# A change to a kernel

A Trainium2 kernel in Tile for eight cores. Each change is traced through the code before it is run; then its result is given, and at the end why.

## The inputs

From the reference program:

~~~python
D_MODEL = 1024
BATCH = 1
SEQ = 256
DEPTH = 1
W_MIX = 1024
N_BRANCH = 3
W_A = W_MIX
H_A = 4
DH_A = W_A // H_A
MLSTM_CHUNK = 64
QK_CONV = 4
W_B = W_MIX
CONF_K = 31
W_C = W_MIX
H_C = 8
DH_C = W_C // H_C
G_C = 2
HPG_C = H_C // G_C
KV_W = G_C * DH_C
CMP_LEN = 32
CMP_STRIDE = 16
CMP_HIDDEN = 256
SLC_LEN = 64
N_SLC = 16
WINDOW = 512
NSA_QBLOCK = 64
NEG = -1e30
IN_SPLITS = (W_A, W_A, W_A, W_A, W_A, H_A, H_A,
             W_B, W_B, W_B,
             W_C, KV_W, KV_W, KV_W, KV_W, KV_W, KV_W, 3 * H_C, W_C,
             N_BRANCH * D_MODEL)
N_IN = sum(IN_SPLITS)
F_GATE_OFFSET = 5 * W_A + H_A
kernel_name = 'hybrid_mlstm_conformer_nsa_trunk'
_first_inputs = setup_float32
_narrow_inputs = setup_float32
~~~

The reference program's inputs, by name, type and shape, before any split over the cores:

~~~text
x: bfloat16 [1, 256, 1024]
c: bfloat16 [1, 1024]
w_ada: bfloat16 [1, 1024, 3072]
b_ada: bfloat16 [1, 3072]
norm_pre: bfloat16 [1, 1024]
norm_post: bfloat16 [1, 1024]
w_in: bfloat16 [1, 1024, 14880]
b_in: bfloat16 [1, 14880]
mlstm_conv_w: bfloat16 [1, 4, 2048]
mlstm_conv_b: bfloat16 [1, 2048]
mlstm_norm: bfloat16 [1, 1024]
conf_dw_w: bfloat16 [1, 31, 1024]
conf_dw_b: bfloat16 [1, 1024]
conf_ln_g: bfloat16 [1, 1024]
conf_ln_b: bfloat16 [1, 1024]
nsa_cmp_pe: bfloat16 [1, 2, 32, 128]
nsa_cmp_w1: bfloat16 [1, 2, 4096, 256]
nsa_cmp_w2: bfloat16 [1, 2, 256, 128]
w_branch: bfloat16 [1, 3, 1024, 1024]
w_out: bfloat16 [1, 1024, 1024]
~~~

## The kernel

This version passes the check below. Lines that stand in the diff are not repeated here, as marked.

~~~python
import ml_dtypes
import numpy as np
import concourse.bass as bass
from concourse import mybir
BF = mybir.dt.bfloat16
F32 = mybir.dt.float32
OP = mybir.AluOpType
ACT = mybir.ActivationFunctionType
AX = mybir.AxisListType
GROUP = [list(range(8))]
AQ, AK, AV, AO, AZ, AI = 0, 1024, 2048, 3072, 4096, 5120
BA, BB, BZ = 5128, 6152, 7176
CQ, CKC, CKS, CG, CZ, MG = 8200, 9224, 9736, 10760, 10784, 11808
def input_shard_spec():
    eight = ("core_a", "core_b", "hbm")
    return {
        "w_ada": (None, None, eight),
        "b_ada": (None, eight),
        "w_branch": (None, None, None, eight),
        "w_out": (None, None, eight),
    }
def kernel(tc, ins, outs):
    nc = tc.nc
    ds = bass.ds
    pe, dve, act, pool, sp = nc.tensor, nc.vector, nc.scalar, nc.gpsimd, nc.sync
    import contextlib
    stack = contextlib.ExitStack()
    cst = stack.enter_context(tc.sbuf_pool(name="cst", bufs=1))
    psp = stack.enter_context(tc.psum_pool(name="psp", bufs=8))
    def sb(shape, dt, name):
# ... lines 31 to 36 stand in the diff
    gg = pid // 4
    dq = pid % 4
    w_in = ins["w_in"][0]
    b_in = ins["b_in"][0]
    wk = w_in.rearrange("(k p) n -> p k n", p=128)
    DEP = mybir.DependencyInfo(mybir.DependencyClass.Sync, mybir.DependencyReason.DATA)
    bulk = []
    def load(dst, src, eng=None):
        d = (eng or sp).dma_start(out=dst, in_=src)
        if len(bulk) >= 3:
            tc.add_manual_dep(d.ins, bulk[-3].ins.name, DEP, reason="pace")
        bulk.append(d)
    pp = np.arange(128)[:, None]
    cc = np.arange(384)[None, :]
    n15 = np.arange(15)[None, :]
    tb_bf = np.concatenate([np.eye(128), np.where(cc - 128 <= pp, 0.0, -1e30),
                            pp <= np.arange(128)[None, :], 16 * n15 + 31 <= pp, 16 * n15 + 31 <= pp + 128], 1)
# ... lines 54 to 87 stand in the diff
    MT = sb([128, 8, 256], BF, "MT")
    OSQ = sb([128, 8, 2], F32, "OSQ")
    FIN = sb([128, 2, 1024], BF, "FIN")
    shared = [ada, KV, partg, UST, YA, YB, YC, MT, OSQ, FIN]
    coll = stack.enter_context(tc.collective(replica_groups=GROUP, shared_outs=[t[:] for t in shared], sems=len(shared)))
# ... lines 93 to 100 stand in the diff
    def rows(i, n, src, eng=pool):
        eng.dma_start(out=srow[i:i + n, :], in_=src)
    def brows(lo, n, off, cols):
        return b_in[lo:lo + 1024 * n].rearrange("(j m) -> j m", m=1024)[:, ds(off, cols)]
    cw = ins["mlstm_conv_w"][0]
    cb = ins["mlstm_conv_b"][0]
    rows(33, 31, ins["conf_dw_w"][0][:, ds(pid * 128, 128)])
    rows(17, 16, cw.rearrange("t (j m) -> (t j) m", m=1024)[:, ds(hh * 256, 256)].rearrange("j (a b) -> j a b", b=128))
# ... lines 109 to 173 stand in the diff
        return colh[:, i:i + 1]
    def cq_(i):
# ... lines 176 to 187 stand in the diff
    dve.scalar_tensor_tensor(s1[:], adaf[:, 8:16], 1.0, gpre, OP.add, OP.mult)
    hT = hTp[:, :, 4:260]
    for kk in range(8):
        src = tps_[kk // 4][:, kk % 4].rearrange("p t n -> p (t n)")
        if kk % 2 == 0:
# ... lines 193 to 208 stand in the diff
    w1 = sb([128, 8, 256], BF, "w1")
    w1v = ins["nsa_cmp_w1"][0].rearrange("j (l4 li d) h -> j li d l4 h", li=4, d=128)
    load(w1[:], w1v[ds(gg, 1), ds(dq, 1)].rearrange("j li d l4 h -> (j li d) l4 h"))
    w_ak = wload("w_ak", hh * 256 + AK, 256)
    w_aq = wload("w_aq", hh * 256 + AQ, 256)
    sp.dma_start(out=brow[0:1, BR_V:BR_V + 768].rearrange("p (j m) -> p j m", m=256), in_=brows(AV, 3, hh * 256, 256).unsqueeze(0))
    w_cq = wload("w_cq", pid * 128 + CQ, 128)
    w_av = wload("w_av", hh * 256 + AV, 256)
    selall = sb([32, 30], BF, "selall")
    sp.dma_start(out=selall[:], in_=selm[:, :])
    w2 = sb([128, 2, 2, 128], BF, "w2")
    load(w2[:].rearrange("p j a d -> p (j a) d"), ins["nsa_cmp_w2"][0].rearrange("j (a p) d -> p (j a) d", p=128))
    w_bz = wload("w_bz", pid * 128 + BZ, 128)
    w_ao = wload("w_ao", hh * 256 + AO, 256)
    sp.dma_start(out=brow[0:1, BR_N:BR_N + 256], in_=ins["mlstm_norm"][0:1, ds(hh * 256, 256)])
    w_az = wload("w_az", hh * 256 + AZ, 256)
    w_cz = wload("w_cz", pid * 128 + CZ, 128)
    w_mg = [wload(f"w_mg{b}", pid * 128 + MG + 1024 * b, 128) for b in range(3)]
    w_br = [sb([128, 8, 128], BF, f"w_br{b}") for b in range(3)]
    for b in (1, 0, 2):
        wsrc = ins["w_branch"][0, b]
        if b == 0:
            load(w_br[b][:].rearrange("p (h e) n -> p h e n", e=2), wsrc.rearrange("(h p e) n -> p h e n", h=4, e=2))
        else:
            load(w_br[b][:], wsrc.rearrange("(p k) n -> p k n", k=8))
    sp.dma_start(out=brow[0:1, BR_P:BR_P + 128], in_=ins["norm_post"][0:1, ds(pid * 128, 128)])
    xs = sb([128, 2, 128], BF, "xs")
    sp.dma_start(out=xs[:], in_=xr[:, :, ds(pid * 128, 128)])
    w_o = sb([128, 8, 128], BF, "w_o")
    load(w_o[:], ins["w_out"][0].rearrange("(p k) n -> p k n", k=8))
# ... lines 239 to 252 stand in the diff
    def hall(k):
# ... lines 254 to 284 stand in the diff
        for c in range(2):
            dve.tensor_copy(XL[:, 4 * c:4 * c + 4, 15 * g:15 * g + 15].rearrange("p l n -> p n l"),
                            cpb[:, g, 4 * c:4 * c + 60].rearrange("p (n l) -> p n l", l=4))
    sg = ps([128, 2, 32])
    for t in range(2):
# ... lines 290 to 295 stand in the diff
    gf = sb([128, 2, 1], F32, "gf")
    gc = sb([128, 2, 3], F32, "gc")
    dve.tensor_copy(gi[:], sgs[:, :, ds(hh, 1)])
    dve.tensor_copy(gf[:], sgs[:, :, ds(hh + 4, 1)])
    dve.tensor_copy(gc[:], sgs[:, :, ds(pid * 3 + 8, 3)])
    gfa = sb([128, 2], F32, "gfa")
    gf2 = gf[:].rearrange("p a b -> p (a b)")
    gi2 = gi[:].rearrange("p a b -> p (a b)")
    dve.scalar_tensor_tensor(gfa[:], gf2, -1.0, gf2, OP.mult, OP.max)
    gfe = sb([128, 2], F32, "gfe")
    act.activation(gfe[:], gfa[:], ACT.Exp, scale=-1.0)
    gfl = sb([128, 2], F32, "gfl")
    act.activation(gfl[:], gfe[:], ACT.Ln, bias=1.0)
    lf = sb([128, 2], F32, "lf")
# ... lines 310 to 342 stand in the diff
    pe.matmul(B_ps[:, 1:2], lhsT=ones_f[:], rhs=lf[:, 0:1], start=False, stop=True)
    Bs = sb([128, 2], F32, "Bs")
    dve.tensor_copy(Bs[:], B_ps[:])
    ga = sb([128, 2], F32, "ga")
# ... lines 347 to 369 stand in the diff
        dve.tensor_scalar(R[:, k, :], identf, ga[:, k:k + 1], None, OP.mult)
    A_ps = ps([128, 256])
    for k in range(2):
        pe.matmul(A_ps[:, 128 * k:128 * k + 128], lhsT=ones_f[:], rhs=R[:, k, :], start=True, stop=False)
        pe.matmul(A_ps[:, 128 * k:128 * k + 128], lhsT=ident, rhs=own_neg[:, 128 * k:128 * k + 128], start=False, stop=True)
    Mx = sb([128, 1], F32, "Mx")
    dve.reduce_max(Mx[:], A_ps[:], axis=AX.X)
    negM = sb([128, 1], F32, "negM")
    dve.tensor_scalar(negM[:], Mx[:], 0.0, -1.0, OP.max, OP.mult)
    Dm = sb([128, 256], F32, "Dm")
# ... lines 380 to 400 stand in the diff
    dve.tensor_copy(KVo[:, 2:4, :], KVv[:, 2:4, ds(gg, 1), :].rearrange("p t g n -> p t (g n)"))
    sums = sb([128, 2, 3], F32, "sums")
    nmx = sb([128, 2, 3], F32, "nmx")
    pbig = {}
    for a in range(2):
        sps = ps([128, 384])
        for t in range(2):
            o = 128 * t
            n = 128 * (t + 1)
            pe.matmul(sps[:, o:o + n], lhsT=cqs[:, 128 * t:128 * t + 128], rhs=KVo[:, 2 * a, 0:n], start=True, stop=False)
            pe.matmul(sps[:, o + n - 128:o + n], lhsT=ident, rhs=cneg, start=False, stop=True)
            dve.reduce_max(nmx[:, t, 1 + a:2 + a], sps[:, o:o + n], axis=AX.X, negate=True)
            p = sb([128, 256], BF, f"pb{a}{t}")
# ... lines 414 to 435 stand in the diff
            for q in range(4):
                pe.matmul(hid_ps[:, j, m, :], lhsT=partg[:, 4 * j + q, 128 * m:128 * m + 128], rhs=sel[:],
                          start=(q == 0), stop=(q == 3))
    hx = hid_ps[:].rearrange("p j m n -> p (j m n)")
    h2 = sb([128, 60], F32, "h2")
    act.activation(h2[:], hx, ACT.Square)
    dve.tensor_scalar(h2[:], h2[:], 0.044715, 1.0, OP.mult, OP.add)
    dve.tensor_tensor(h2[:], h2[:], hx, OP.mult)
    ht = sb([128, 60], F32, "ht")
    act.activation(ht[:], h2[:], ACT.Tanh, scale=0.7978845608028654)
    hid = sb([128, 2, 2, 15], BF, "hid")
    dve.scalar_tensor_tensor(hid[:].rearrange("p j m n -> p (j m n)"), ht[:], 1.0, hx, OP.add, OP.mult)
    kcp = ps([128, 15])
    for m in range(2):
        pe.matmul(kcp[:], lhsT=w2[:, 0, m, :], rhs=hid[:, 0, m, :], start=(m == 0), stop=(m == 1))
    kcT = sb([128, 15], BF, "kcT")
    act.mul(kcT[:], kcp[:], 0.5)
# ... lines 453 to 469 stand in the diff
    dve.tensor_tensor(pce[:], pce[:], cm01, OP.mult)
    dve.tensor_reduce(sums[:, :, 0:1], pce[:], axis=AX.X, op=OP.add)
    ptp = ps([128, 2, 128], BF)
    for k in range(2):
# ... lines 474 to 485 stand in the diff
    dn = sb([128, 1], F32, "dn")
    dve.tensor_scalar(dn[:], num[:, 256:257], -1.0, emt[:], OP.mult, OP.max)
    dve.tensor_tensor(dn[:], num[:, 256:257], dn[:], OP.max)
    rinv = sb([128, 1], F32, "rinv")
    dve.reciprocal(rinv[:], dn[:])
    bst = sb([128, 6], F32, "bst")
    dve.bn_stats(bst[:], num[:, 0:256])
    mv = sb([128, 2], F32, "mv")
    dve.bn_aggr(mv[:], bst[:])
    vv = sb([128, 1], F32, "vv")
    dve.scalar_tensor_tensor(vv[:], rinv[:], rinv[:], mv[:, 1:2], OP.mult, OP.mult)
    dve.tensor_scalar(vv[:], vv[:], 1e-5, None, OP.add)
    pool.tensor_tensor(vv[:], vv[:], mhalf[:, 0:1], OP.pow)
    sr = sb([128, 1], F32, "sr")
# ... lines 500 to 538 stand in the diff
    dve.scalar_tensor_tensor(fac[:], gct[:], 1.0, sums[:], OP.add, OP.mult)
    oT = ps([128, 256])
    for t in range(2):
        dve.tensor_scalar(pc[:, t, 0:15], pce[:, t, :], fac[:, t, 0:1], None, OP.mult)
        n = 128 * (t + 1)
        for a in range(2):
            dve.tensor_scalar(pbig[a, t][:, 0:n], pbig[a, t][:, 0:n], fac[:, t, 1 + a:2 + a], None, OP.mult)
        nb = 2 * (t + 1) + 1
        tpp = ps([128, 5, 128], BF)
        srcs = []
        for a in range(2):
            for b in range(t + 1):
                srcs.append((pbig[a, t][:, 128 * b:128 * b + 128], vt[:, 2 * a + b, :]))
        srcs.append((pc[:, t, :], vc[:]))
        for i, (s, _) in enumerate(srcs):
            pe.transpose(tpp[:, i, :], s, ident)
        tps = sb([128, 5, 128], BF, f"tps{t}")
        if t == 0:
            act.copy(tps[:, 0:nb, :], tpp[:, 0:nb, :])
        else:
# ... lines 559 to 585 stand in the diff
    for e in range(2):
        pe.transpose(yap[:, e, :], ya[:, e:256:2], ident)
    yaT = sb([128, 256], BF, "yaT")
    act.copy(yaT[:], yap[:].rearrange("p e n -> p (e n)"))
    bcast(YA[:], yaT[:])
    czp = ps([128, 256])
    proj_T(czp[:], w_cz, 0, 128, hall)
    tcz = sb([128, 256], F32, "tcz")
    act.activation(tcz[:], czp[:], ACT.Tanh, bias=ch_(8), scale=0.5)
    czb = sb([128, 256], F32, "czb")
    act.activation(czb[:], czp[:], ACT.Identity, bias=cq_(8), scale=0.25)
    Gc = sb([128, 256], F32, "Gc")
    dve.scalar_tensor_tensor(Gc[:], tcz[:], 1.0, czb[:], OP.add, OP.mult)
    yc = sb([128, 256], BF, "yc")
    dve.tensor_tensor(yc[:], oT[:], Gc[:], OP.mult)
    bcast(YC[:], yc[:], **CH8)
    sgm = []
    for b in range(3):
        mp = ps([128, 256])
        proj_T(mp[:], w_mg[b], 0, 128, hall)
        tm = sb([128, 256], F32, f"tm{b}")
        act.activation(tm[:], mp[:], ACT.Tanh, bias=ch_(9 + b), scale=0.5)
        s = sb([128, 256], F32, f"sgm{b}")
        pool.tensor_scalar(s[:], tm[:], 0.5, 0.5, OP.mult, OP.add)
        sgm.append(s)
    gcol = sb([128, 1], F32, "gcol")
    dve.tensor_copy(gcol[:], adaf[:, ds(pid + 16, 1)])
    gdiag = sb([128, 128], F32, "gdiag")
    pool.tensor_scalar(gdiag[:], identf, gcol[:], None, OP.mult)
    gps = ps([128, 2, 128])
    pe.matmul(gps[:, 0, :], lhsT=ones_f[:], rhs=gdiag[:], start=True, stop=True)
    pe.matmul(gps[:, 1, :], lhsT=ones[:], rhs=brow[:, BR_P:BR_P + 128], start=True, stop=True)
    gnp0 = sb([128, 128], F32, "gnp0")
    act.copy(gnp0[:], gps[:, 0, :])
    gnp = sb([128, 128], F32, "gnp")
    dve.tensor_tensor(gnp[:], gnp0[:], gps[:, 1, :], OP.mult)
    def brhs(b, k):
        if b == 0:
            h, e = k // 2, k % 2
            return YA[:, 2 * h:2 * h + 2, 128 * e:128 * e + 128]
        return (YB if b == 1 else YC)[:, k, :]
    mt = [sb([128, 256], F32, f"mt{b}") for b in range(3)]
    for b in (1, 0, 2):
        bp = ps([128, 256])
        for k in range(8):
            pe.matmul(bp[:], lhsT=w_br[b][:, k, :], rhs=brhs(b, k), start=(k == 0), stop=(k == 7))
        dve.tensor_tensor(mt[b][:], bp[:], sgm[b][:], OP.mult)
    m01 = sb([128, 256], F32, "m01")
    pool.tensor_tensor(m01[:], mt[0][:], mt[1][:], OP.add)
    mg = sb([128, 256], BF, "mgd")
    dve.tensor_tensor(mg[:], m01[:], mt[2][:], OP.add)
    bcast(MT[:], mg[:], **CH8)
    ops = ps([128, 2, 128])
    for t in range(2):
        for k in range(8):
            pe.matmul(ops[:, t, :], lhsT=MT[:, k, 128 * t:128 * t + 128], rhs=w_o[:, k, :], start=(k == 0), stop=(k == 7))
    osq = sb([128, 2], F32, "osq")
    oj = sb([128, 2, 128], F32, "oj")
    for t in range(2):
        act.activation(oj[:, t, :], ops[:, t, :], ACT.Square, accum_out=osq[:, t:t + 1])
    bcast(OSQ[:], osq[:])
    og = sb([128, 2, 128], F32, "og")
    for t in range(2):
        dve.tensor_tensor(og[:, t, :], ops[:, t, :], gnp[:], OP.mult)
    orr = sb([128, 2], F32, "orr")
    dve.tensor_reduce(orr[:], OSQ[:].rearrange("p r t -> p t r"), axis=AX.X, op=OP.add)
    dve.tensor_scalar(orr[:], orr[:], 1.0 / 1024, 1e-6, OP.mult, OP.add)
    pool.tensor_tensor(orr[:], orr[:], mhalf[:, 0:2], OP.pow)
    fin = sb([128, 2, 128], BF, "fin")
    for t in range(2):
        dve.scalar_tensor_tensor(fin[:, t, :], og[:, t, :], orr[:, t:t + 1], xs[:, t, :], OP.mult, OP.add)
    bcast(FIN[:], fin[:], "R p t c -> S p t (R c)")
    sp.dma_start(out=outs[0][0].rearrange("(t p) f -> p t f", p=128), in_=FIN[:])
    stack.close()
~~~

## The check

Each version is built for the chip and then run in the instruction-level simulator with its race detector on. The run must end, and the outputs must be finite and agree with the reference within bounds. A version can fail by a data race, a semaphore race, a deadlock, NaN or inf, wrong values, a read of memory that it has not written, or a refusal by the build. The simulator fills memory that was never written with NaN and refuses most reads of bytes that still belong to an earlier tile. Tile gives a tile its slot at its first write; tiles of one tag take their slots in the order in which the code first writes them, while other ready work may be reordered; a deadlock over slots is found when the kernel is built.

## Change 1, to the kernel above

~~~diff
--- before.py
+++ after.py
@@ -31,6 +31,7 @@
         return cst.tile(shape, dt, name=name)
     def ps(shape, dt=F32):
         return psp.tile(shape, dt, name="ps", tag="ps")
+    stack.enter_context(tc.manual_schedule())
     pid = nc.partition_id()
     hh = pid // 2
     qh = pid % 2
@@ -54,34 +55,55 @@
     tb_bf = nc.inline_tensor(tb_bf.astype(ml_dtypes.bfloat16), name="tb_bf")
     selm = np.concatenate([np.eye(30), np.ones((1, 30)), np.zeros((1, 30))], 0)
     selm = nc.inline_tensor(selm.astype(ml_dtypes.bfloat16), name="selm")
-    sm1 = sb([19, 128], BF, "sm1")
+    smc = sb([8, 128], BF, "smc")
+    sm1 = sb([11, 128], BF, "sm1")
     tbf = sb([128, 670], BF, "tbf")
     x_sb = sb([128, 2, 1024], BF, "x_sb")
     wada = sb([128, 8, 384], BF, "wada")
     xr = ins["x"][0].rearrange("(t p) d -> p t d", p=128)
     wadak = ins["w_ada"][0].rearrange("(k p) n -> p k n", p=128)
-    sp.dma_start(out=sm1[0:8, :], in_=ins["c"][0].rearrange("(a b) -> a b", b=128))
+    sp.dma_start(out=smc[:], in_=ins["c"][0].rearrange("(a b) -> a b", b=128))
     act.dma_start(out=tbf[:, 0:128], in_=tb_bf[:, 0:128])
-    load(wada[:, 0:4, :], wadak[:, 0:4, :])
-    pool.dma_start(out=sm1[8:16, :], in_=ins["norm_pre"][0].rearrange("(a b) -> a b", b=128))
-    pool.dma_start(out=sm1[16:19, :], in_=ins["b_ada"][0].rearrange("(a b) -> a b", b=128))
-    load(wada[:, 4:8, :], wadak[:, 4:8, :])
+    sp.dma_start(out=wada[:, 0:4, :], in_=wadak[:, 0:4, :])
     act.dma_start(out=x_sb[:, 0, :], in_=xr[:, 0, :])
-    act.dma_start(out=x_sb[:, 1, :], in_=xr[:, 1, :])
+    sp.dma_start(out=x_sb[:, 1, :], in_=xr[:, 1, :])
+    sp.dma_start(out=wada[:, 4:8, :], in_=wadak[:, 4:8, :])
+    pool.dma_start(out=sm1[0:8, :], in_=ins["norm_pre"][0].rearrange("(a b) -> a b", b=128))
+    pool.dma_start(out=sm1[8:11, :], in_=ins["b_ada"][0].rearrange("(a b) -> a b", b=128))
+    ident = tbf[:, 0:128]
+    band = tbf[:, 128:512]
+    cneg = tbf[:, 256:384]
+    cm01 = tbf[:, 640:670].rearrange("p (t n) -> p t n", t=2)
     ones = sb([128, 128], BF, "ones")
     dve.memset(ones[:], 1.0)
     brow = sb([128, 1312], BF, "brow")
-    dve.memset(brow[:], 0.0)
     ones_f = sb([128, 128], F32, "ones_f")
     dve.memset(ones_f[:], 1.0)
     mhalf = sb([128, 4], F32, "mhalf")
     dve.memset(mhalf[:], -0.5)
     hTp = sb([128, 8, 260], BF, "hTp")
     dve.memset(hTp[:, :, 0:4], 0.0)
+    dve.memset(brow[:], 0.0)
+    halo = sb([128, 2], F32, "halo")
+    dve.memset(halo[:, 0:1], 0.0)
+    dve.memset(halo[:, 1:2], 1.0)
+    XL = sb([128, 8, 32], BF, "XL")
+    dve.memset(XL[:, :, 31:32], 0.0)
+    apad = sb([128, 286], BF, "apad")
+    dve.memset(apad[:, 0:30], 0.0)
+    kpre = [sb([128, 260], BF, f"kpre{a}") for a in range(2)]
+    for a in range(2):
+        dve.memset(kpre[a][:, 0:4], 0.0)
+    V = sb([128, 2, 257], BF, "V")
+    dve.memset(V[:, :, 256:257], 1.0)
+    vc = sb([128, 128], BF, "vc")
+    dve.memset(vc[:], 0.0)
+    pc = sb([128, 2, 128], BF, "pc")
+    dve.memset(pc[:], 0.0)
     ada = sb([128, 8, 3], F32, "ada")
     KV = sb([128, 8, 256], BF, "KV")
     partg = sb([32, 8, 256], BF, "partg")
-    UST = sb([128, 8, 4], F32, "UST")
+    UST = sb([128, 2, 8, 6], F32, "UST")
     YA = sb([128, 8, 256], BF, "YA")
     YB = sb([128, 8, 256], BF, "YB")
     YC = sb([128, 8, 256], BF, "YC")
@@ -93,8 +115,9 @@
     free_sems = list(coll.sems)
     def bcast(dst, src, pattern="R p f -> S p R f", **kw):
         recv = free_sems.pop(0)
-        inc = coll.remote_dma_broadcast_einops(dst, src, remote_sem=recv, repeat=pattern, **kw)
-        coll.wait_inc(recv, inc, acquire=[dst])
+        send = coll.remote_dma_broadcast_einops(dst, src, remote_sem=recv, repeat=pattern, **kw)
+        coll.wait_inc(recv, 16, acquire=[dst])
+        return send
     CH8 = dict(pattern="R (a k) t -> S (R a) k t", sizes={"k": 8})
     NR = 76
     srow = sb([NR, 128], BF, "srow")
@@ -109,65 +132,65 @@
     rows(12, 1, b_in[ds(pid * 128 + CKS, 128)].unsqueeze(0))
     rows(4, 4, brows(BA, 4, pid * 128, 128))
     rows(0, 4, brows(AQ, 2, hh * 256, 256).rearrange("j (a b) -> j a b", b=128), act)
+    rows(64, 1, ins["conf_ln_g"][0:1, ds(pid * 128, 128)], sp)
+    rows(65, 1, ins["conf_ln_b"][0:1, ds(pid * 128, 128)], sp)
+    rows(8, 4, brows(CZ, 4, pid * 128, 128), sp)
+    w_sm = sb([128, 8, 32], BF, "w_sm")
+    sp.dma_start(out=w_sm[:, :, 0:8], in_=wk[:, :, AI:AI + 8])
+    sp.dma_start(out=w_sm[:, :, 8:32], in_=wk[:, :, CG:CG + 24])
+    warm = ps([128, 128])
+    for i in range(38):
+        pe.matmul(warm[:], lhsT=ones[:], rhs=ones[:], start=True, stop=True)
+    dummy = sb([128, 1], F32, "dummy")
+    act.activation(dummy[:], mhalf[:, 0:1], ACT.Tanh)
+    pt = ps([128, 8], BF)
+    pe.transpose(pt[:], smc[:], tbf[0:8, 0:8])
+    cT = sb([128, 8], BF, "cT")
+    dve.tensor_copy(cT[:], pt[:])
+    ada_ps = ps([128, 3])
+    pts = ps([128, 11], BF)
+    pe.transpose(pts[:], sm1[:], tbf[0:11, 0:11])
+    gb = sb([128, 11], F32, "gb")
+    dve.tensor_copy(gb[:], pts[:])
+    gpre, bada = gb[:, 0:8], gb[:, 8:11]
+    ssq = sb([128, 3], F32, "ssq")
+    junk = sb([128, 1024], BF, "junk")
+    junk2 = sb([128, 1024], BF, "junk2")
+    rs = sb([128, 2], F32, "rs")
+    xn = sb([128, 2, 1024], BF, "xn")
+    act.activation(junk[:], x_sb[:, 0, :], ACT.Square, accum_out=ssq[:, 0:1])
+    dve.tensor_scalar(rs[:, 0:1], ssq[:, 0:1], 1.0 / 1024, 1e-6, OP.mult, OP.add)
+    pool.tensor_tensor(rs[:, 0:1], rs[:, 0:1], mhalf[:, 0:1], OP.pow)
+    act.activation(junk[:, 0:512], x_sb[:, 1, 0:512], ACT.Square, accum_out=ssq[:, 1:2])
+    dve.scalar_tensor_tensor(junk2[:, 0:512], x_sb[:, 1, 512:1024], 1.0, x_sb[:, 1, 512:1024], OP.mult, OP.mult, accum_out=ssq[:, 2:3])
     rows(66, 2, b_in[ds(gg * 256 + CKC, 256)].rearrange("(a b) -> a b", b=128), act)
     rows(68, 8, ins["nsa_cmp_pe"][0].rearrange("j (a b) d -> j a b d", b=4)[ds(gg, 1), :, ds(dq, 1), :].rearrange("j a b d -> (j a) (b d)"), act)
     rows(13, 4, cb.rearrange("(j m) -> j m", m=1024)[:, ds(hh * 256, 256)].rearrange("j (a b) -> j a b", b=128), act)
-    rows(64, 1, ins["conf_ln_g"][0:1, ds(pid * 128, 128)], sp)
-    rows(65, 1, ins["conf_ln_b"][0:1, ds(pid * 128, 128)], sp)
-    rows(8, 4, brows(CZ, 4, pid * 128, 128), sp)
-    def wload(name, col, n, eng=sp):
-        t = sb([128, 8, n], BF, name)
-        load(t[:], wk[:, :, ds(col, n)], eng)
-        return t
-    w_kv = wload("w_kv", pid * 128 + CKS, 128)
-    act.dma_start(out=tbf[:, 128:670], in_=tb_bf[:, 128:670])
-    w_bb = wload("w_bb", pid * 128 + BB, 128)
-    ident = tbf[:, 0:128]
-    band = tbf[:, 128:512]
-    cneg = tbf[:, 256:384]
-    cm01 = tbf[:, 640:670].rearrange("p (t n) -> p t n", t=2)
-    warm = ps([128, 128])
-    for i in range(20):
-        pe.matmul(warm[:], lhsT=ones[:], rhs=ones[:], start=True, stop=True)
-    pt = ps([128, 19], BF)
-    pe.transpose(pt[:], sm1[:], tbf[0:19, 0:19])
-    cT = sb([128, 8], BF, "cT")
-    dve.tensor_copy(cT[:], pt[:, 0:8])
-    gb = sb([128, 11], F32, "gb")
-    dve.tensor_copy(gb[:], pt[:, 8:19])
-    gpre, bada = gb[:, 0:8], gb[:, 8:11]
-    ada_ps = ps([128, 3])
+    dve.tensor_scalar(xn[:, 0, :], x_sb[:, 0, :], rs[:, 0:1], None, OP.mult)
     for j in range(3):
         for k in range(8):
             pe.matmul(ada_ps[:, j:j + 1], lhsT=wada[:, k, 128 * j:128 * j + 128], rhs=cT[:, k:k + 1],
                       start=(k == 0), stop=(k == 7))
+    dve.tensor_scalar(rs[:, 1:2], ssq[:, 1:2], ssq[:, 2:3], 1.0 / 1024, OP.add, OP.mult)
+    dve.tensor_scalar(rs[:, 1:2], rs[:, 1:2], 1e-6, None, OP.add)
     ada_s = sb([128, 3], F32, "ada_s")
-    ssq = sb([128, 2], F32, "ssq")
-    junk = sb([128, 1024], BF, "junk")
-    junk2 = sb([128, 1024], BF, "junk2")
-    act.activation(junk[:], x_sb[:, 0, :], ACT.Square, accum_out=ssq[:, 0:1])
-    dve.scalar_tensor_tensor(junk2[:], x_sb[:, 1, :], 1.0, x_sb[:, 1, :], OP.mult, OP.mult, accum_out=ssq[:, 1:2])
-    rs = sb([128, 2], F32, "rs")
-    dve.tensor_scalar(rs[:], ssq[:], 1.0 / 1024, 1e-6, OP.mult, OP.add)
-    pool.tensor_tensor(rs[:], rs[:], mhalf[:, 0:2], OP.pow)
-    dve.tensor_tensor(ada_s[:], ada_ps[:], bada, OP.add)
+    ada_add = dve.tensor_tensor(ada_s[:], ada_ps[:], bada, OP.add)
     bcast(ada[:], ada_s[:])
-    xn = sb([128, 2, 1024], BF, "xn")
-    for t in range(2):
-        dve.tensor_scalar(xn[:, t, :], x_sb[:, t, :], rs[:, t:t + 1], None, OP.mult)
-    tps_ = []
-    for k4 in range(2):
-        tp = ps([128, 4, 2, 128], BF)
-        for k in range(4):
-            for t in range(2):
-                pe.transpose(tp[:, k, t, :], xn[:, t, 128 * (4 * k4 + k):128 * (4 * k4 + k) + 128], ident)
-        tps_.append(tp)
+    pool.tensor_tensor(rs[:, 1:2], rs[:, 1:2], mhalf[:, 0:1], OP.pow)
+    tps_ = [ps([128, 4, 2, 128], BF) for k4 in range(2)]
     bt = ps([128, NR], BF)
-    pe.transpose(bt[:], srow[:], tbf[0:NR, 0:NR])
+    for t in range(2):
+        for kk in range(8):
+            pe.transpose(tps_[kk // 4][:, kk % 4, t, :], xn[:, t, 128 * kk:128 * kk + 128], ident)
+        if t == 0:
+            pe.transpose(bt[:], srow[:], tbf[0:NR, 0:NR])
     col = sb([128, NR], F32, "col")
+    colh = sb([128, NR], F32, "colh")
+    colq = sb([128, NR], F32, "colq")
+    dve.tensor_scalar(xn[:, 1, :], x_sb[:, 1, :], rs[:, 1:2], None, OP.mult)
     dve.tensor_copy(col[:], bt[:])
-    colh = sb([128, NR], F32, "colh")
     dve.tensor_scalar(colh[:], col[:], 0.5, None, OP.mult)
+    dve.tensor_scalar(colq[:], col[:], 0.25, None, OP.mult)
     def cc_(i):
         return col[:, i:i + 1]
     def ch_(i):
@@ -176,12 +199,25 @@
         return colq[:, i:i + 1]
     ddw = sb([128, 31, 128], BF, "ddw")
     dqk = sb([128, 16, 128], BF, "dqk")
-    for i in range(12):
-        dve.tensor_scalar(ddw[:, i, :], ident, ch_(33 + i), None, OP.mult)
-    for i in range(12, 20):
-        act.activation(ddw[:, i, :], ident, ACT.Copy, scale=ch_(33 + i))
-    for i in (2, 6, 10, 14, 3, 7, 11):
-        pool.tensor_scalar(dqk[:, i, :], ident, cc_(17 + i), None, OP.mult)
+    def dd(i, eng):
+        if eng is act:
+            act.activation(ddw[:, i, :], ident, ACT.Copy, scale=ch_(33 + i))
+        else:
+            eng.tensor_scalar(ddw[:, i, :], ident, ch_(33 + i), None, OP.mult)
+    def dk(i, eng):
+        if eng is act:
+            act.activation(dqk[:, i, :], ident, ACT.Copy, scale=cc_(17 + i))
+        else:
+            eng.tensor_scalar(dqk[:, i, :], ident, cc_(17 + i), None, OP.mult)
+    colb = sb([128, 8], BF, "colb")
+    dve.tensor_copy(colb[:], col[:, 68:76])
+    dve.tensor_copy(XL[:, :, 30:31], colb[:].unsqueeze(2))
+    for i in range(0, 4):
+        dd(i, act)
+    for i in range(4, 8):
+        dd(i, dve)
+    for i in range(8, 12):
+        dd(i, pool)
     adaf = ada[:].rearrange("p a b -> p (a b)")
     shift = adaf[:, 0:8]
     s1 = sb([128, 8], F32, "s1")
@@ -193,16 +229,18 @@
             act.activation(hT[:, kk, :], src, ACT.Identity, bias=shift[:, kk:kk + 1], scale=s1[:, kk:kk + 1])
         else:
             dve.tensor_scalar(hT[:, kk, :], src, s1[:, kk:kk + 1], shift[:, kk:kk + 1], OP.mult, OP.add)
-    for i in range(20, 31):
-        dve.tensor_scalar(ddw[:, i, :], ident, ch_(33 + i), None, OP.mult)
-    def brow_load(off, n, src):
-        act.dma_start(out=brow[0:1, off:off + n], in_=src)
+    def wload(name, col, n, eng=sp):
+        t = sb([128, 8, n], BF, name)
+        load(t[:], wk[:, :, ds(col, n)], eng)
+        return t
+    w_kv = sb([128, 8, 128], BF, "w_kv")
+    bulk.append(sp.dma_start(out=w_kv[:], in_=wk[:, :, ds(pid * 128 + CKS, 128)]))
+    tc.add_manual_dep(bulk[0].ins, ada_add.ins.name, DEP, reason="behind the ada exchange")
+    w_bb = wload("w_bb", pid * 128 + BB, 128)
+    w_ba = wload("w_ba", pid * 128 + BA, 128)
+    sp.dma_start(out=tbf[:, 128:670], in_=tb_bf[:, 128:670])
     BR_S, BR_V, BR_O, BR_Z, BR_N, BR_D, BR_P = 0, 32, 288, 544, 800, 1056, 1184
-    w_ba = wload("w_ba", pid * 128 + BA, 128)
     w_cmp = wload("w_cmp", gg * 256 + CKC, 256)
-    w_sm = sb([128, 8, 32], BF, "w_sm")
-    sp.dma_start(out=w_sm[:, :, 0:8], in_=wk[:, :, AI:AI + 8])
-    load(w_sm[:, :, 8:32], wk[:, :, CG:CG + 24])
     sp.dma_start(out=brow[0:1, BR_D:BR_D + 128], in_=ins["conf_dw_b"][0:1, ds(pid * 128, 128)])
     sp.dma_start(out=brow[0:1, BR_S:BR_S + 8], in_=b_in[AI:AI + 8].unsqueeze(0))
     sp.dma_start(out=brow[0:1, BR_S + 8:BR_S + 32], in_=b_in[CG:CG + 24].unsqueeze(0))
@@ -239,14 +277,11 @@
     xh = sb([128, 8, 64], BF, "xh")
     hq = sb([128, 8, 132], BF, "hq")
     own_neg = sb([128, 256], BF, "own_neg")
-    halo = sb([128, 2], F32, "halo")
     qhf = sb([128, 1], F32, "qhf")
     sel = sb([32, 15], BF, "sel")
     cmneg = sb([128, 2, 15], F32, "cmneg")
     identf = sb([128, 128], F32, "identf")
     utf = sb([128, 128], F32, "utf")
-    colb = sb([128, 8], BF, "colb")
-    colq = sb([128, NR], F32, "colq")
     def proj_T(out, w, c0, n, rhs):
         for k in range(8):
             pe.matmul(out, lhsT=w[:, k, c0:c0 + n], rhs=rhs(k), start=(k == 0), stop=(k == 7))
@@ -254,31 +289,29 @@
         return hT[:, k, :]
     kvp = ps([128, 256])
     proj_T(kvp[:], w_kv, 0, 128, hall)
+    bbp = ps([128, 256])
+    proj_T(bbp[:], w_bb, 0, 128, hall)
+    bap = ps([128, 256])
+    proj_T(bap[:], w_ba, 0, 128, hall)
     kv_s = sb([128, 256], BF, "kv_s")
     act.activation(kv_s[:], kvp[:], ACT.Identity, bias=cc_(12))
     bcast(KV[:], kv_s[:])
-    bbp = ps([128, 256])
-    proj_T(bbp[:], w_bb, 0, 128, hall)
+    dve.tensor_copy(xh[:], hT.rearrange("p k (c f) -> p k c f", f=4)[:, :, :, ds(dq, 1)].rearrange("p k c f -> p k (c f)"))
+    for i in range(20, 31):
+        dd(i, dve)
+    for i in range(12, 16):
+        dd(i, pool)
     tb = sb([128, 256], F32, "tb")
     act.activation(tb[:], bbp[:], ACT.Tanh, bias=ch_(5), scale=0.5)
-    bap = ps([128, 256])
-    proj_T(bap[:], w_ba, 0, 128, hall)
+    for i in range(16, 20):
+        dd(i, act)
     bab = sb([128, 256], F32, "bab")
     act.activation(bab[:], bap[:], ACT.Identity, bias=cc_(4))
-    apad = sb([128, 286], BF, "apad")
-    dve.memset(apad[:, 0:30], 0.0)
     dve.scalar_tensor_tensor(apad[:, 30:286], tb[:], 1.0, bab[:], OP.add, OP.mult)
-    for i in (15, 0, 4, 8, 12, 1, 5, 9, 13):
-        pool.tensor_scalar(dqk[:, i, :], ident, cc_(17 + i), None, OP.mult)
-    dve.tensor_copy(xh[:], hT.rearrange("p k (c f) -> p k c f", f=4)[:, :, :, ds(dq, 1)].rearrange("p k c f -> p k (c f)"))
-    dve.tensor_copy(colb[:], col[:, 68:76])
     cps = ps([128, 2, 64])
     for g in range(2):
         for k in range(8):
             pe.matmul(cps[:, g, :], lhsT=w_cmp[:, k, 128 * g:128 * g + 128], rhs=xh[:, k, :], start=(k == 0), stop=(k == 7))
-    XL = sb([128, 8, 32], BF, "XL")
-    dve.memset(XL[:, :, 31:32], 0.0)
-    dve.tensor_copy(XL[:, :, 30:31], colb[:].unsqueeze(2))
     cpb = sb([128, 2, 64], BF, "cpb")
     for g in range(2):
         dve.tensor_scalar(cpb[:, g, :], cps[:, g, :], cc_(66 + g), None, OP.add)
@@ -290,6 +323,12 @@
         for k in range(8):
             pe.matmul(sg[:, t, :], lhsT=hT[:, k, 128 * t:128 * t + 128], rhs=w_sm[:, k, :], start=(k == 0), stop=False)
         pe.matmul(sg[:, t, :], lhsT=ones[:], rhs=brow[:, BR_S:BR_S + 32], start=False, stop=True)
+    dve.tensor_copy(identf[:], ident)
+    dve.tensor_copy(utf[:], tbf[:, 512:640])
+    utf = utf[:]
+    identf = identf[:]
+    dve.tensor_copy(own_neg[:], band[:, ds(128 - qh * 128, 256)])
+    dve.tensor_copy(qhf[:], halo[:, ds(qh, 1)])
     sgs = sb([128, 2, 32], F32, "sgs")
     dve.tensor_copy(sgs[:], sg[:])
     gi = sb([128, 2, 1], F32, "gi")
@@ -310,33 +349,36 @@
     dve.scalar_tensor_tensor(lf[:], gf2, 0.0, gfl[:], OP.min, OP.subtract)
     gct = sb([128, 2, 3], F32, "gct")
     act.activation(gct[:], gc[:], ACT.Tanh, scale=0.5)
-    dve.tensor_copy(identf[:], ident)
-    dve.tensor_copy(utf[:], tbf[:, 512:640])
-    utf = utf[:]
-    identf = identf[:]
-    dve.tensor_copy(own_neg[:], band[:, ds(128 - qh * 128, 256)])
-    dve.memset(halo[:, 0:1], 0.0)
-    dve.memset(halo[:, 1:2], 1.0)
-    dve.tensor_copy(qhf[:], halo[:, ds(qh, 1)])
+    u_ps = ps([128, 2, 128])
+    ust = sb([128, 2, 6], F32, "ust")
+    for t in range(2):
+        for i in range(31):
+            pe.matmul(u_ps[:, t, :], lhsT=apad[:, i + 128 * t:i + 128 * t + 128], rhs=ddw[:, i, :], start=(i == 0), stop=False)
+        pe.matmul(u_ps[:, t, :], lhsT=ones[:], rhs=brow[:, BR_D:BR_D + 128], start=False, stop=True)
+        dve.bn_stats(ust[:, t, :], u_ps[:, t, :])
+    bcast(UST[:], ust[:], "R p t c -> S p t R c")
     dve.tensor_copy(hq[:], hTp[:, :, ds(qh * 128, 132)])
-    u_ps = [ps([128, 128]) for t in range(2)]
-    for t in range(2):
-        for i in range(31):
-            pe.matmul(u_ps[t][:], lhsT=apad[:, i + 128 * t:i + 128 * t + 128], rhs=ddw[:, i, :], start=(i == 0), stop=False)
-        pe.matmul(u_ps[t][:], lhsT=ones[:], rhs=brow[:, BR_D:BR_D + 128], start=False, stop=True)
-    ust = sb([128, 4], F32, "ust")
-    u_s = sb([128, 2, 128], F32, "u_s")
-    uj = sb([128, 2, 128], F32, "uj")
-    for t in range(2):
-        act.activation(u_s[:, t, :], u_ps[t][:], ACT.Copy, accum_out=ust[:, t:t + 1])
-        act.activation(uj[:, t, :], u_ps[t][:], ACT.Square, accum_out=ust[:, 2 + t:3 + t])
-    bcast(UST[:], ust[:])
+    for i in (2, 6, 10, 14, 3, 7, 11, 15):
+        dk(i, pool)
     part = ps([32, 256])
     for l4 in range(8):
         pe.matmul(part[:], lhsT=XL[:, l4, :], rhs=w1[:, l4, :], start=(l4 == 0), stop=(l4 == 7))
     part_s = sb([32, 256], BF, "part_s")
     act.copy(part_s[:], part[:])
     bcast(partg[:], part_s[:])
+    def silu2(dst, src, i, tmp_name, shape):
+        th = sb(shape, F32, tmp_name + "t")
+        xb = sb(shape, F32, tmp_name + "x")
+        act.activation(th[:], src, ACT.Tanh, bias=ch_(i), scale=0.5)
+        dve.tensor_scalar(xb[:], src, cc_(i), None, OP.add)
+        dve.scalar_tensor_tensor(dst, th[:], 1.0, xb[:], OP.add, OP.mult)
+    kT = sb([128, 2, 256], BF, "kT")
+    qT = sb([128, 2, 128], BF, "qT")
+    kps, qps = [], []
+    for a in range(2):
+        kp = ps([128, 256])
+        proj_T(kp[:], w_ak, 128 * a, 128, hall)
+        act.activation(kpre[a][:, 4:260], kp[:], ACT.Identity, bias=cc_(2 + a))
     B_ps = ps([128, 2])
     pe.matmul(B_ps[:, 0:1], lhsT=utf, rhs=lf[:, 0:1], start=True, stop=True)
     pe.matmul(B_ps[:, 1:2], lhsT=utf, rhs=lf[:, 1:2], start=True, stop=False)
@@ -347,23 +389,19 @@
     dve.tensor_tensor(ga[:], gi2, Bs[:], OP.subtract)
     Bo = sb([128, 1], F32, "Bo")
     dve.tensor_copy(Bo[:], Bs[:, ds(qh, 1)])
-    def silu2(dst, src, i, tmp_name, shape):
-        th = sb(shape, F32, tmp_name + "t")
-        xb = sb(shape, F32, tmp_name + "x")
-        act.activation(th[:], src, ACT.Tanh, bias=ch_(i), scale=0.5)
-        dve.tensor_scalar(xb[:], src, cc_(i), None, OP.add)
-        dve.scalar_tensor_tensor(dst, th[:], 1.0, xb[:], OP.add, OP.mult)
-    kT = sb([128, 2, 256], BF, "kT")
-    qT = sb([128, 2, 128], BF, "qT")
-    for a in range(2):
-        kp = ps([128, 256])
-        proj_T(kp[:], w_ak, 128 * a, 128, hall)
-        kpre = sb([128, 260], BF, f"kpre{a}")
-        dve.memset(kpre[:, 0:4], 0.0)
-        act.activation(kpre[:, 4:260], kp[:], ACT.Identity, bias=cc_(2 + a))
+    for i in (0, 4, 8, 12, 1, 5, 9, 13):
+        dk(i, dve)
+    qpre = []
+    for a in range(2):
+        qp = ps([128, 132])
+        proj_T(qp[:], w_aq, 128 * a, 128, lambda k: hq[:, k, :])
+        qpre.append(sb([128, 132], BF, f"qpre{a}"))
+        act.activation(qpre[a][:], qp[:], ACT.Identity, bias=cc_(a))
+        dve.tensor_scalar(qpre[a][:, 0:4], qpre[a][:, 0:4], qhf[:], None, OP.mult)
+    for a in range(2):
         kc = ps([128, 256])
         for t in range(4):
-            pe.matmul(kc[:], lhsT=dqk[:, 4 * t + 2 + a, :], rhs=kpre[:, 1 + t:257 + t], start=(t == 0), stop=(t == 3))
+            pe.matmul(kc[:], lhsT=dqk[:, 4 * t + 2 + a, :], rhs=kpre[a][:, 1 + t:257 + t], start=(t == 0), stop=(t == 3))
         silu2(kT[:, a, :], kc[:], 15 + a, f"ks{a}", [128, 256])
     R = sb([128, 2, 128], F32, "R")
     for k in range(2):
@@ -380,21 +418,22 @@
     act.activation(Dm[:], A_ps[:], ACT.Exp, bias=negM[:])
     emt = sb([128, 1], F32, "emt")
     act.activation(emt[:], Bo[:], ACT.Exp, bias=negM[:], scale=-1.0)
-    for a in range(2):
-        qp = ps([128, 132])
-        proj_T(qp[:], w_aq, 128 * a, 128, lambda k: hq[:, k, :])
-        qpre = sb([128, 132], BF, f"qpre{a}")
-        act.activation(qpre[:], qp[:], ACT.Identity, bias=cc_(a))
-        dve.tensor_scalar(qpre[:, 0:4], qpre[:, 0:4], qhf[:], None, OP.mult)
-        qc = ps([128, 128])
-        for t in range(4):
-            pe.matmul(qc[:], lhsT=dqk[:, 4 * t + a, :], rhs=qpre[:, 1 + t:129 + t], start=(t == 0), stop=(t == 3))
-        silu2(qT[:, a, :], qc[:], 13 + a, f"qs{a}", [128, 128])
     SC = 128 ** -0.5
     cqp = ps([128, 256])
     proj_T(cqp[:], w_cq, 0, 128, hall)
     cqs = sb([128, 256], BF, "cqs")
     dve.tensor_scalar(cqs[:], cqp[:], cc_(7), SC, OP.add, OP.mult)
+    for a in range(2):
+        qc = ps([128, 128])
+        for t in range(4):
+            pe.matmul(qc[:], lhsT=dqk[:, 4 * t + a, :], rhs=qpre[a][:, 1 + t:129 + t], start=(t == 0), stop=(t == 3))
+        silu2(qT[:, a, :], qc[:], 13 + a, f"qs{a}", [128, 128])
+    for t in range(2):
+        vp = ps([128, 256])
+        for k in range(8):
+            pe.matmul(vp[:], lhsT=hT[:, k, 128 * t:128 * t + 128], rhs=w_av[:, k, :], start=(k == 0), stop=False)
+        pe.matmul(vp[:], lhsT=ones[:], rhs=brow[:, BR_V:BR_V + 256], start=False, stop=True)
+        act.copy(V[:, t, 0:256], vp[:])
     KVo = sb([128, 4, 256], BF, "KVo")
     KVv = KV[:].rearrange("p (t g) n -> p t g n", g=2)
     dve.tensor_copy(KVo[:, 0:2, :], KVv[:, 0:2, ds(gg, 1), :].rearrange("p t g n -> p t (g n)"))
@@ -414,22 +453,43 @@
             act.activation(p[:, 0:n], sps[:, o:o + n], ACT.Exp, bias=nmx[:, t, 1 + a:2 + a],
                            accum_out=sums[:, t, 1 + a:2 + a])
             pbig[a, t] = p
-    V = sb([128, 2, 257], BF, "V")
-    dve.memset(V[:, :, 256:257], 1.0)
-    for t in range(2):
-        vp = ps([128, 256])
-        for k in range(8):
-            pe.matmul(vp[:], lhsT=hT[:, k, 128 * t:128 * t + 128], rhs=w_av[:, k, :], start=(k == 0), stop=False)
-        pe.matmul(vp[:], lhsT=ones[:], rhs=brow[:, BR_V:BR_V + 256], start=False, stop=True)
-        act.copy(V[:, t, 0:256], vp[:])
     S_ps = ps([128, 256])
     for a in range(2):
         pe.matmul(S_ps[:], lhsT=qT[:, a, :], rhs=kT[:, a, :], start=(a == 0), stop=(a == 1))
     Pm = sb([128, 256], BF, "Pm")
     dve.scalar_tensor_tensor(Pm[:], S_ps[:], 1.0 / 64, Dm[:], OP.mult, OP.mult)
+    bzp = ps([128, 256])
+    proj_T(bzp[:], w_bz, 0, 128, hall)
+    tbz = sb([128, 256], F32, "tbz")
+    act.activation(tbz[:], bzp[:], ACT.Tanh, bias=ch_(6), scale=0.5)
+    bzb = sb([128, 256], F32, "bzb")
+    act.activation(bzb[:], bzp[:], ACT.Identity, bias=cc_(6))
+    Gb = sb([128, 256], F32, "Gb")
+    dve.scalar_tensor_tensor(Gb[:], tbz[:], 1.0, bzb[:], OP.add, OP.mult)
+    umv = sb([128, 2, 2], F32, "umv")
+    for t in range(2):
+        dve.bn_aggr(umv[:, t, :], UST[:, t, :, :])
+    uv = sb([128, 2], F32, "uv")
+    dve.tensor_scalar(uv[:].unsqueeze(2), umv[:, :, 1:2], 0.0, 1e-5, OP.max, OP.add)
+    pool.tensor_tensor(uv[:], uv[:], mhalf[:, 0:2], OP.pow)
+    un = sb([128, 2, 128], BF, "un")
+    for t in range(2):
+        dve.tensor_scalar(un[:, t, :], u_ps[:, t, :], umv[:, t, 0:1], uv[:, t:t + 1], OP.subtract, OP.mult)
+    unp = ps([128, 2, 128], BF)
+    for t in range(2):
+        pe.transpose(unp[:, t, :], un[:, t, :], ident)
+    unf = unp[:].rearrange("p t n -> p (t n)")
+    tl = sb([128, 256], F32, "tl")
+    act.activation(tl[:], unf, ACT.Tanh, bias=ch_(65), scale=ch_(64))
+    zl = sb([128, 256], F32, "zl")
+    dve.tensor_scalar(zl[:], unf, cq_(64), cq_(65), OP.mult, OP.add)
+    yl = sb([128, 256], F32, "yl")
+    dve.scalar_tensor_tensor(yl[:], tl[:], 1.0, zl[:], OP.add, OP.mult)
+    yb = sb([128, 256], BF, "yb")
+    dve.tensor_tensor(yb[:], yl[:], Gb[:], OP.mult)
+    bcast(YB[:], yb[:], **CH8)
     dve.tensor_copy(sel[:], selall[:, ds(gg * 15, 15)])
     dve.tensor_scalar(cmneg[:], cm01, 1.0, 1e30, OP.subtract, OP.mult)
-    dve.tensor_scalar(colq[:], col[:], 0.25, None, OP.mult)
     hid_ps = ps([128, 2, 2, 15])
     for j in range(2):
         for m in range(2):
@@ -453,17 +513,19 @@
     vcp = ps([15, 128])
     for m in range(2):
         pe.matmul(vcp[:], lhsT=hid[:, 1, m, :], rhs=w2[:, 1, m, :], start=(m == 0), stop=(m == 1))
-    vc = sb([128, 128], BF, "vc")
-    dve.memset(vc[:], 0.0)
     act.mul(vc[0:15, :], vcp[:], 0.5)
+    vtp = ps([128, 4, 128], BF)
+    for a in range(2):
+        for t in range(2):
+            pe.transpose(vtp[:, 2 * a + t, :], KVo[:, 1 + 2 * a, 128 * t:128 * t + 128], ident)
+    vt = sb([128, 4, 128], BF, "vt")
+    dve.tensor_copy(vt[:], vtp[:])
     scp = ps([128, 2, 15])
     for t in range(2):
         pe.matmul(scp[:, t, :], lhsT=cqs[:, 128 * t:128 * t + 128], rhs=kcT[:], start=True, stop=True)
     scm = sb([128, 2, 15], F32, "scm")
     dve.tensor_tensor(scm[:], scp[:], cmneg[:], OP.add)
     dve.tensor_reduce(nmx[:, :, 0:1], scm[:], axis=AX.X, op=OP.max, negate=True)
-    pc = sb([128, 2, 128], BF, "pc")
-    dve.memset(pc[:], 0.0)
     pce = sb([128, 2, 15], F32, "pce")
     for t in range(2):
         act.activation(pce[:, t, :], scm[:, t, :], ACT.Exp, bias=nmx[:, t, 0:1])
@@ -474,12 +536,6 @@
         pe.transpose(ptp[:, k, :], Pm[:, 128 * k:128 * k + 128], ident)
     PT = sb([128, 2, 128], BF, "PT")
     dve.tensor_copy(PT[:], ptp[:])
-    vtp = ps([128, 4, 128], BF)
-    for a in range(2):
-        for t in range(2):
-            pe.transpose(vtp[:, 2 * a + t, :], KVo[:, 1 + 2 * a, 128 * t:128 * t + 128], ident)
-    vt = sb([128, 4, 128], BF, "vt")
-    dve.tensor_copy(vt[:], vtp[:])
     num = ps([128, 257])
     for k in range(2):
         pe.matmul(num[:], lhsT=PT[:, k, :], rhs=V[:, k, :], start=(k == 0), stop=(k == 1))
@@ -500,39 +556,27 @@
     dve.tensor_tensor(sr[:], vv[:], rinv[:], OP.mult)
     yn = sb([128, 256], F32, "yn")
     dve.tensor_scalar(yn[:], num[:, 0:256], mv[:, 0:1], sr[:], OP.subtract, OP.mult)
-    usum = sb([128, 4], F32, "usum")
-    dve.tensor_reduce(usum[:], UST[:].rearrange("p r c -> p c r"), axis=AX.X, op=OP.add)
-    dve.tensor_scalar(usum[:], usum[:], 1.0 / 1024, None, OP.mult)
-    um2 = sb([128, 2], F32, "um2")
-    dve.tensor_tensor(um2[:], usum[:, 0:2], usum[:, 0:2], OP.mult)
-    uv = sb([128, 2], F32, "uv")
-    dve.tensor_tensor(uv[:], usum[:, 2:4], um2[:], OP.subtract)
-    dve.tensor_scalar(uv[:], uv[:], 0.0, 1e-5, OP.max, OP.add)
-    pool.tensor_tensor(uv[:], uv[:], mhalf[:, 0:2], OP.pow)
-    un = sb([128, 2, 128], BF, "un")
-    for t in range(2):
-        dve.tensor_scalar(un[:, t, :], u_s[:, t, :], usum[:, t:t + 1], uv[:, t:t + 1], OP.subtract, OP.mult)
-    bzp = ps([128, 256])
-    proj_T(bzp[:], w_bz, 0, 128, hall)
-    tbz = sb([128, 256], F32, "tbz")
-    act.activation(tbz[:], bzp[:], ACT.Tanh, bias=ch_(6), scale=0.5)
-    bzb = sb([128, 256], F32, "bzb")
-    act.activation(bzb[:], bzp[:], ACT.Identity, bias=cc_(6))
-    Gb = sb([128, 256], F32, "Gb")
-    dve.scalar_tensor_tensor(Gb[:], tbz[:], 1.0, bzb[:], OP.add, OP.mult)
-    unp = ps([128, 2, 128], BF)
-    for t in range(2):
-        pe.transpose(unp[:, t, :], un[:, t, :], ident)
-    unf = unp[:].rearrange("p t n -> p (t n)")
-    tl = sb([128, 256], F32, "tl")
-    act.activation(tl[:], unf, ACT.Tanh, bias=ch_(65), scale=ch_(64))
-    zl = sb([128, 256], F32, "zl")
-    dve.tensor_scalar(zl[:], unf, cq_(64), cq_(65), OP.mult, OP.add)
-    yl = sb([128, 256], F32, "yl")
-    dve.scalar_tensor_tensor(yl[:], tl[:], 1.0, zl[:], OP.add, OP.mult)
-    yb = sb([128, 256], BF, "yb")
-    dve.tensor_tensor(yb[:], yl[:], Gb[:], OP.mult)
-    bcast(YB[:], yb[:], **CH8)
+    def ptok(w, br):
+        p = ps([128, 256])
+        for k in range(8):
+            pe.matmul(p[:], lhsT=hq[:, k, 4:132], rhs=w[:, k, :], start=(k == 0), stop=False)
+        pe.matmul(p[:], lhsT=ones[:], rhs=brow[:, br:br + 256], start=False, stop=True)
+        return p
+    op_ = ptok(w_ao, BR_O)
+    to = sb([128, 256], F32, "to")
+    act.activation(to[:], op_[:], ACT.Tanh, scale=0.5)
+    zp_ = ptok(w_az, BR_Z)
+    tz = sb([128, 256], F32, "tz")
+    act.activation(tz[:], zp_[:], ACT.Tanh, scale=0.5)
+    zq = sb([128, 256], F32, "zq")
+    act.activation(zq[:], zp_[:], ACT.Copy, scale=0.25)
+    nrm = ps([128, 256])
+    pe.matmul(nrm[:], lhsT=ones[:], rhs=brow[:, BR_N:BR_N + 256], start=True, stop=True)
+    Gm = sb([128, 256], F32, "Gm")
+    G1 = sb([128, 256], F32, "G1")
+    dve.scalar_tensor_tensor(G1[:], to[:], 1.0, nrm[:], OP.add, OP.mult)
+    dve.scalar_tensor_tensor(Gm[:], tz[:], 1.0, zq[:], OP.add, OP.mult)
+    pool.tensor_tensor(Gm[:], Gm[:], G1[:], OP.mult)
     dve.tensor_scalar(sums[:], sums[:], 1e-30, None, OP.max)
     dve.reciprocal(sums[:], sums[:])
     fac = sb([128, 2, 3], F32, "fac")
@@ -559,27 +603,6 @@
             dve.tensor_copy(tps[:, 0:nb, :], tpp[:, 0:nb, :])
         for i, (_, v) in enumerate(srcs):
             pe.matmul(oT[:, 128 * t:128 * t + 128], lhsT=v, rhs=tps[:, i, :], start=(i == 0), stop=(i == nb - 1))
-    def ptok(w, br):
-        p = ps([128, 256])
-        for k in range(8):
-            pe.matmul(p[:], lhsT=hq[:, k, 4:132], rhs=w[:, k, :], start=(k == 0), stop=False)
-        pe.matmul(p[:], lhsT=ones[:], rhs=brow[:, br:br + 256], start=False, stop=True)
-        return p
-    op_ = ptok(w_ao, BR_O)
-    to = sb([128, 256], F32, "to")
-    act.activation(to[:], op_[:], ACT.Tanh, scale=0.5)
-    zp_ = ptok(w_az, BR_Z)
-    tz = sb([128, 256], F32, "tz")
-    act.activation(tz[:], zp_[:], ACT.Tanh, scale=0.5)
-    zq = sb([128, 256], F32, "zq")
-    act.activation(zq[:], zp_[:], ACT.Copy, scale=0.25)
-    nrm = ps([128, 256])
-    pe.matmul(nrm[:], lhsT=ones[:], rhs=brow[:, BR_N:BR_N + 256], start=True, stop=True)
-    Gm = sb([128, 256], F32, "Gm")
-    G1 = sb([128, 256], F32, "G1")
-    dve.scalar_tensor_tensor(G1[:], to[:], 1.0, nrm[:], OP.add, OP.mult)
-    dve.scalar_tensor_tensor(Gm[:], tz[:], 1.0, zq[:], OP.add, OP.mult)
-    pool.tensor_tensor(Gm[:], Gm[:], G1[:], OP.mult)
     ya = sb([128, 256], BF, "ya")
     dve.tensor_tensor(ya[:], yn[:], Gm[:], OP.mult)
     yap = ps([128, 2, 128], BF)
~~~

### Trace

1. Hunks in order.
 - `tc.manual_schedule()` is entered.
 - `sm1` [19,128] splits into `smc` [8,128] and `sm1` [11,128]. Loads move between queues, and memsets of `halo`, `XL`, `apad`, `kpre`, `V`, `vc`, `pc` move to the front. `UST` becomes [128,2,8,6].
 - `bcast` waits for 16 and returns the send.
 - The front section is rewritten: `warm`, `pt`, `pts`, `ssq` [128,3], `rs`, `xn`, `ada_ps`, `tps_`, `bt`, `col/colh/colq`.
 - `dd`/`dk` build `ddw` and `dqk`, partly later. `wload` moves, and `w_kv` gets a manual dependency on `ada_add`.
 - Projections are reordered. `identf`, `utf`, `own_neg`, `qhf` move up. `u_ps` becomes one [128,2,128] tile with `bn_stats`. `silu2`, `kpre`, `qpre`, the V projection, the B branch, `vtp` and `ptok` move.

2. Small front tiles. `pe.transpose(pt[:], smc[:], tbf[0:8, 0:8])` reads rows that the sp DMA writes in full. `pts` reads `sm1[:]`, whose rows 0–7 and 8–10 come from two pool DMAs. `gb` has 11 columns: `gpre` is 0:8, `bada` 8:11. The count 11 is odd; the Trainium skill's PSUM page says a 2-byte transpose then zeroes the half-word after the last element. That half-word lies past column 10 in a bank padded for this tile alone, so nothing else is hit. The identity block tbf[:,0:128] is loaded by act beforehand. This closes.

3. RMS statistics. `ssq[:, 0:1]` is written by act over x_sb token block 0, then `rs[:, 0:1]` by dve and the pool power. For block 1, act squares columns 0–511 into `ssq[:,1:2]` and dve columns 512–1023 into `ssq[:,2:3]`. Next, `dve.tensor_scalar(rs[:, 1:2], ssq[:, 1:2], ssq[:, 2:3], 1.0 / 1024, OP.add, OP.mult)` gives the mean square, 1e-6 is added, and the pool raises it to −0.5. Every byte has a writer above its reader.

4. Normalised x. Is each half of `xn` written before it is read? The first half is: `dve.tensor_scalar(xn[:, 0, :], x_sb[:, 0, :], rs[:, 0:1], None, OP.mult)` stands above the `ada_ps` matmuls. The transposes then run:
 - t=0, kk=0: reads xn[:,0,0:128] into tps_[0][:,0,0,:]. Written.
 - t=0, kk=7: reads xn[:,0,896:1024] into tps_[1][:,3,0,:]. Written. Then `pe.transpose(bt[:], srow[:], tbf[0:NR, 0:NR])`.
 - t=1, kk=0: reads xn[:,1,0:128]. The writers of `xn` above this line number one, and it covers only index 0.
 - t=1, kk=7: reads xn[:,1,896:1024], likewise without a writer.
 
 The only writer of the second half is `dve.tensor_scalar(xn[:, 1, :], x_sb[:, 1, :], rs[:, 1:2], None, OP.mult)`, below the loop, after the declarations of `col`, `colh`, `colq`. The removed lines wrote both halves in `for t in range(2)` before any transpose.

5. Could a tracked dependency still put the write first? Dependencies follow traced order: the transposes are traced first, so the pair is a write after a read. The dve write waits for the PE reads, not the reverse, and the manual schedule gives no cause to swap them. Even with reordering allowed, that edge holds the write back. `xn` is a single-use tile in a `bufs=1` pool, and its second half has no earlier accessor. The eight reads therefore take 1024 bf16 columns on 128 partitions that no instruction has written.

6. What follows from that read. The bytes are NaN fill. If the run went on, PSUM `tps_[..][:, :, 1, :]` would carry it into `hT` columns 128–255, and so into every projection. The read itself is the earlier event. The order is fixed by an edge, so it is not a race.

7. Other front reads. `colq` now has its writer beside `colh`. `srow` rows 66–75 and 13–16 are loaded on act above `bt`. `XL` column 30 comes from `colb`, columns 0–29 from the g loop, column 31 from its memset. `brow` is memset before its row loads.

8. `w_kv` and the pace chain. `tc.add_manual_dep(bulk[0].ins, ada_add.ins.name, ...)` makes the sp load wait for a dve add that needs `wada`, `smc`, `sm1`, all issued earlier. No cycle appears.

9. `bcast`: the wait changes from `inc` to 16. The lines do not print what the call returned or how senders count, so the value cannot be settled. No verdict rests on it.

10. PSUM. `u_ps` is held from the convolution to `un`, while `part`, `kp`, `B_ps`, `qp`, `kc`, `A_ps` and later tiles pass by. The slots come from a free pool, and each of those is evacuated close to its fill, so one held bank of eight leaves seven. `u_ps` [128,2,128] F32 takes 1 KiB per partition, within one bank; its t=1 group starts after its t=0 group ends, so the `start` clear loses no open sum.

11. Layer-norm statistics. `bn_stats` gives six values per core and token, and `UST[:, t, :, :]` is [128,8,6] for `bn_aggr`; the core counts are equal. `umv[:, t, 0:1]` is the mean, `umv[:, :, 1:2]` the variance. `un` reads `u_ps` directly on dve, one PSUM tensor input. This closes.

12. Moved work. `dk` fills dqk 2,6,10,14,3,7,11,15 on pool and 0,4,8,12,1,5,9,13 on dve: sixteen indices, each once, all above the `kc` and `qc` loops. `dd` covers 0–3, 4–7, 8–11, 12–15, 16–19, 20–30 before `u_ps`. `qhf` is read after its copy from the early-set `halo`.

13. Weighing. The semaphore count in step 9 remains unprinted. The read in step 4 is certain on every schedule and comes near the start of the kernel. The forecast is a read of never-written memory: the t=1 transposes of `xn`, with NaN downstream as the second face of the same fault.

Verdict before the run: it reads memory that it has not written, or goes out of bounds (chance of passing: 3 in 100).

### Result

The version produced NaN or inf.

~~~text
concourse.bass_interp.WorkerFailure: Worker process crashed during simulation: 1 (exit code 1), 2 (exit code 1), 6 (exit code 1)
Worker 1 raised bass_rust.NonfiniteError: ps_269 has 16384 nan elements, 50%
(The other workers' errors are in this exception's `raised`, and on stderr.)
~~~

## Trying a fix

Step 4 found this fault, and step 6 its spread. In the message, 16384 at 50% fits a read of 32768 elements, the [128, 256] `src` that the `hT` loop takes from `tps_`, with columns 128–255 NaN on 128 partitions. The `xn[:, 1, :]` writer has to stand above the transposes.

~~~diff
--- before.py
+++ after.py
@@ -178,4 +178,5 @@
     bcast(ada[:], ada_s[:])
     pool.tensor_tensor(rs[:, 1:2], rs[:, 1:2], mhalf[:, 0:1], OP.pow)
+    dve.tensor_scalar(xn[:, 1, :], x_sb[:, 1, :], rs[:, 1:2], None, OP.mult)
     tps_ = [ps([128, 4, 2, 128], BF) for k4 in range(2)]
     bt = ps([128, NR], BF)
@@ -188,5 +189,4 @@
     colh = sb([128, NR], F32, "colh")
     colq = sb([128, NR], F32, "colq")
-    dve.tensor_scalar(xn[:, 1, :], x_sb[:, 1, :], rs[:, 1:2], None, OP.mult)
     dve.tensor_copy(col[:], bt[:])
     dve.tensor_scalar(colh[:], col[:], 0.5, None, OP.mult)
~~~

The t=1 transposes become reads after the write of `xn[:, 1, :]`, which itself follows the pool power on `rs[:, 1:2]`. The vector engine still meets this write before the copy of `bt`, so no new cycle or tile arises. What remains is what the NaN stopped short of: the broadcasts with a count of 16 and the `bn_aggr` over [128, 8, 6]. Each looks sound in the code, so passing is likely. Chance of passing: 86 in 100.

The patched version passed the check.

The run confirms that writing `xn[:, 1, :]` above the loop clears the NaN, and that the rest of the change passes with it; the patched version was not run on a chip. One of the broadcasts with a count of 16 was not beyond the NaN: the `hT` loop, which reads `tps_`, scales by `ada`, so the broadcast of `ada` had already been passed in the failing run. The patch cures the fault and gives up nothing of the change: the vector queue keeps its order, and the t=0 transposes still read only the first half. Moving the t=1 transposes below the old write would also serve.

## Why change 1 failed

The rule comes from the code: a write has to stand in program order above the instruction that reads its bytes, because dependencies follow traced order. Before the change, the removed `for t in range(2)` wrote both halves of `xn` above every transpose, and that alone protected them.

On a chip, by the code, the t=1 transposes would read whatever bytes lay in `xn`, so tokens 128 to 255 would be wrong: a run there is harmed too (not run).

The trace in hindsight. Steps 4 and 5 decided it: the writer count and the direction of the dependency. The cause was reached, though step 13 put "a read of never-written memory" first, and the message reports NaN in a PSUM tile instead.

Step 6 is false in "and so into every projection". On cores with `qh` = 0, `hq` copies `hTp` columns 0 to 131, four zero columns and tokens 0 to 127, so `qp` and both `ptok` results have no NaN.

Step 9 left the count of 16 open because what the call returned is not printed. A push adds 2 per sender, 16 from eight. The patched version keeps the printed 16 and passed, so that doubt is settled for the check.

To carry over. When a loop's body is split into separate statements and reordered, list for each index of the tile the write that stands above the first read. A write below the read becomes a write after a read and does not rescue it.
